# A change to a kernel

A Trainium2 kernel in Tile. Each change is traced through the code before it is run; then its result is given, and at the end why.

## The inputs

From the reference program:

~~~python
D_MODEL = 1024
BATCH = 1
SEQ = 512
DEPTH = 2
POOL_GROUPS = 4
POOL_GROUP_DIM = D_MODEL // 16
POOL_WIDTH = POOL_GROUPS * POOL_GROUP_DIM
POOL_WINDOWS = (2, 4, 8, 16)
MLA_HEADS = 8
MLA_NOPE_DIM = D_MODEL // 16
MLA_ROPE_DIM = D_MODEL // 32
MLA_V_DIM = D_MODEL // 16
MLA_Q_RANK = 3 * D_MODEL // 8
MLA_KV_RANK = D_MODEL // 4
MLA_QK_DIM = MLA_NOPE_DIM + MLA_ROPE_DIM
MLA_WIDTH = MLA_HEADS * MLA_V_DIM
ROPE_THETA = 10000.0
Q_BLOCK = 128
LRU_WIDTH = D_MODEL // 4
LRU_HEADS = 4
LRU_HEAD_DIM = LRU_WIDTH // LRU_HEADS
CONV_WIDTH = 4
LRU_C = 8.0
N_BRANCH = 3
D_FF = 4 * D_MODEL
EPS = 1e-6
IN_POOL_END = POOL_WIDTH
IN_Q_END = IN_POOL_END + MLA_Q_RANK
IN_KV_END = IN_Q_END + MLA_KV_RANK + MLA_ROPE_DIM
IN_LRU_END = IN_KV_END + LRU_WIDTH
IN_COLS = IN_LRU_END + N_BRANCH * D_MODEL
HEAD_DIM = 128
BLOCK = 128
GRID_W = 64
NEG_INF = -1e30
RET_HEADS = D_MODEL // 256
RET_DK = 128
RET_DV = 256
RET_CHUNK = 128
RET_THETA = 10000.0
SWA_HEADS = D_MODEL // HEAD_DIM
def setup_inputs(seed=0):
    out = dict(first_inputs(seed))
    for name, value in second_inputs(seed + 1).items():
        if name != "x":
            out[name + "_2"] = value
    return out
def setup_inputs(seed=0):
    import zlib
    import numpy as np
    out = dict(_drawn_inputs(seed))
    spreads = {}
    factors = {'g_q': 8.0,
     'g_kv': 4.527,
     'b_lru_a': 8.0,
     'b_lru_x': 8.0,
     'b_gate': 8.0,
     'ret_norm_2': 2.884,
     'swa_q_norm_2': 8.0,
     'swa_k_norm_2': 8.0,
     'swa_sink_2': 8.0,
     'ax_q_norm_2': 8.0,
     'ax_k_norm_2': 8.0}
    for name, (base, spread) in spreads.items():
        noise = np.random.default_rng([zlib.crc32(name.encode()), seed]).standard_normal(out[name].shape)
        drawn = base * np.exp(spread * noise) if base else spread * noise
        out[name] = __import__('jax').numpy.asarray(drawn.astype(out[name].dtype))
    for name, factor in factors.items():
        out[name] = (out[name] * factor).astype(out[name].dtype)
    return out
~~~

## The kernel

This version passes the check below. Parts that the changes do not touch are left out, as marked.

~~~python
import contextlib
import math
import numpy as np
import concourse.bass as bass
import concourse.tile as tile
from concourse import mybir
F32 = mybir.dt.float32
F32R = mybir.dt.float32r
AF = mybir.ActivationFunctionType
ALU = mybir.AluOpType
AX = mybir.AxisListType
S = 512
D = 1024
P = 128
KD = D // P
FF = 4 * D
KF = FF // P
NB = S // P
EPS = 1e-6
NEG = -1e30
HM = 8
QK = 96
QR = 384
KVR = 256
ROPE = 32
POOL0, QL0, KV0, KR0, LRU0, GATE0 = 0, 256, 640, 896, 928, 1184
RH = 4
SWH = 8
GW = 64
AHEAD = 3
def _rng(a, n=P):
    return tuple(range(a, a + n))
def _gemm(name, l, cols, k0=0, nk=KD):
    return [(name, l, _rng((k0 + k) * P), tuple(cols)) for k in range(nk)]
def _pairs(cols):
    return tuple(tuple(cols[i:i + P]) for i in range(0, len(cols), P))
def slab_ckv(l, i):
    return _gemm("w_in", l, _rng(KV0 + P * i))
def slab_kr(l):
    kr = list(range(KR0, KR0 + 32))
    sw = kr[16:] + kr[:16]
    return _gemm("w_in", l, kr + sw + kr + sw)
def slab_in(l, c0):
    return _gemm("w_in", l, _rng(c0))
def q_cols(h):
    nope = list(range(h * QK, h * QK + 64))
    rp = list(range(h * QK + 64, h * QK + 96))
    sw = rp[16:] + rp[:16]
    return nope + rp + sw if h % 2 == 0 else rp + sw + nope
def slab_qup(l, n):
    out = []
    for t in range(8 * n, 8 * n + 8):
        h, k = divmod(t, 3)
        out.append(("w_q_up", l, _rng(k * P), tuple(q_cols(h))))
    return out
def slab_kn(l):
    out = []
    for j in range(HM // 2):
        cols = _rng(2 * j * P, 64) + _rng((2 * j + 1) * P, 64)
        for k in range(2):
            out.append(("w_kv_up", l, _rng(k * P), cols))
    return out
def slab_v(l):
    out = []
    for k in range(2):
        for j in range(4):
            cols = _rng(2 * j * P + 64, 64) + _rng((2 * j + 1) * P + 64, 64)
            out.append(("w_kv_up", l, _rng(k * P), cols))
    return out
def slab_diag(l):
    out = []
    for name in ("w_pool_grp", "w_lru_a", "w_lru_x"):
        for c in range(2):
            out.append((name, (l, 2 * c), "diag", None))
    return out + [None, None]
def slab_cat_a(l, n):
    out = []
    for d in (2 * n, 2 * n + 1):
        for k in range(2):
            out.append(("w_pool_proj", l, _rng(k * P), _rng(d * P)))
        for k in range(2):
            out.append(("w_lru_proj", l, _rng(k * P), _rng(d * P)))
    return out
def slab_cat_b(l, n):
    return [("w_mla_o", l, _rng(k * P), _rng(d * P)) for d in (2 * n, 2 * n + 1) for k in range(4)]
def slab_tok(name, l, c0, half):
    out = []
    for k in range(4 * half, 4 * half + 4):
        for j in range(2):
            out.append((name, l, _rng(k * P), _rng(c0 + j * P)))
    return out
def slab_out(name, l, k0, n):
    return [(name, l, _rng((k0 + k) * P), _rng(d * P)) for d in (2 * n, 2 * n + 1) for k in range(4)]
def ax_cols(c0):
    return [c0 + i for i in list(range(0, 32)) + list(range(64, 96)) + list(range(32, 64)) + list(range(96, 128))]
def ffn_plan(n1, n2, l):
    out = [_gemm(n1, l, _rng(f * P)) for f in range(9)]
    nf = 9
    for g in range(KF // 8):
        for d in range(KD):
            out.append(_gemm(n2, l, _rng(d * P), k0=8 * g))
            if nf < KF:
                out.append(_gemm(n1, l, _rng(nf * P)))
                nf += 1
    return out
R_Q, R_K, R_V, R_G, S_Q, S_K, S_V = 0, 512, 1024, 2048, 3072, 4096, 4352
# ... lines 107 to 151 left out
def vec_plan():
    at, n = {}, 0
    for name, w in (
        ("g_mix", 16), ("g_ffn", 16), ("g_q", 6), ("g_kv", 4), ("pool_scale", 4), ("conv_w", 16), ("conv_b", 4),
        ("b_lru_a", 4), ("b_lru_x", 4), ("b_gate", 48), ("g_final", 8), ("norm_mix_2", 16), ("norm_mlp_2", 16),
        ("ret_norm_2", 8), ("swa_q_norm_2", 1), ("swa_k_norm_2", 1), ("ax_q", 1), ("ax_k", 1),
        ("sink", 8), ("soft", 12),
    ):
        at[name] = n
        n += w
    return at, n
def const_tables():
    f = np.float32
    def angles(pos, dim, theta=10000.0):
        inv = f(theta) ** (-np.arange(0, dim, 2, dtype=f) / f(dim))
        return (pos.astype(f)[None, :] * inv.astype(f)[:, None]).astype(f)
# ... lines 168 to 170 left out
    rc, rs = np.concatenate([c, c]), np.concatenate([-s, s])
# ... lines 172 to 196 left out
    ret = np.concatenate([np.tile(np.cos(a), (2, 1)), np.concatenate([np.sin(a), -np.sin(a)])], axis=1)
    ar, ac = angles(pos // GW, 64), angles(pos % GW, 64)
    a = np.concatenate([ar, ac])
    ax = np.concatenate([np.tile(np.cos(a), (2, 1)), np.concatenate([np.sin(a), -np.sin(a)])], axis=1)
# ... lines 201 to 204 left out
def build(tc, a, upto=None):
    nc = tc.nc
    plan = slab_plan()
    V, NV = vec_plan()
    es = contextlib.ExitStack()
    def pool(name, bufs, stack=es, **kw):
        if kw.get("space") is None:
            kw["reuse_waits"] = "tile"
        return stack.enter_context(tc.tile_pool(name=name, bufs=bufs, **kw))
# ... lines 214 to 217 left out
    nrm = pool("nrm", 1)
    psp = pool("ps", 1, space=bass.MemoryType.PSUM)
    dram = pool("dr", 1, space=bass.MemoryType.DRAM)
    def ps(tag):
        t = psp.tile([P, S], F32, name="ps_" + tag, tag=tag, bufs={"acc": 4, "s": 2, "tr": 1, "o": 1}[tag])
        return t
    vec = cpool.tile([P, NV], F32, name="vec")
    nc.sync.dma_start(vec, a["vec"])
    def vc(name, i=0, n=1):
        return vec[:, V[name] + i:V[name] + i + n]
    slabs = {}
    pos = [0, 0]
    def fetch():
        i = pos[0]
        if i >= len(plan):
            return
        pos[0] += 1
        w = rawp.tile([P, 8, P], F32, name="w")
        nc.sync.dma_start(w, a["w"][i])
        h = hip.tile([P, 8, P], F32R, name="h")
        nc.scalar.activation(h, w, AF.Copy)
        lo = lop.tile([P, 8, P], F32R, name="lo")
        nc.vector.tensor_sub(lo, w, h.bitcast(F32))
        slabs[i] = (h, lo)
    def slab(want):
        i = pos[1]
        assert plan[i] == want, (i, plan[i][0], want[0])
        pos[1] += 1
        while pos[0] < min(len(plan), i + 1 + AHEAD):
            fetch()
        return slabs.pop(i)
    def mm3(out, w, x, first, last):
        nc.tensor.matmul(out, w[0], x[0], start=first, stop=False)
        nc.tensor.matmul(out, w[0], x[1], start=False, stop=False)
        nc.tensor.matmul(out, w[1], x[0], start=False, stop=last)
    def mul(out, x, y, eng=None):
        (eng or nc.vector).tensor_mul(out, x, y)
    def add(out, x, y, eng=None):
        (eng or nc.vector).tensor_add(out, x, y)
    def stt(out, x, s, y, op0=ALU.mult, op1=ALU.mult):
        nc.vector.scalar_tensor_tensor(out, x, s, y, op0=op0, op1=op1)
    def split(hi, lo, src, scale=None):
        if scale is None:
            nc.scalar.activation(hi, src, AF.Copy)
            nc.vector.tensor_sub(lo, src, hi.bitcast(F32))
        else:
            nc.scalar.activation(hi, src, AF.Copy, scale=scale)
            stt(lo, src, scale, hi.bitcast(F32), op1=ALU.subtract)
    onesf = cpool.tile([P, P], F32, name="onesf")
    nc.vector.memset(onesf, 1.0)
    ones = cpool.tile([P, P], F32R, name="ones")
    nc.vector.tensor_copy(ones, onesf)
    ident = cpool.tile([P, P], F32, name="ident")
    nc.sync.dma_start(ident, a["cst"][:, 3 * S:3 * S + P])
    xh = cpool.tile([P, KD, S], F32R, name="xh")
    xl = cpool.tile([P, KD, S], F32R, name="xl")
    def gemm(w, acc=None, k0=0, nk=KD, x=None):
        acc = acc if acc is not None else ps("acc")
        for k in range(nk):
            xx = (xh[:, k], xl[:, k]) if x is None else x(k)
            mm3(acc, (w[0][:, k0 + k], w[1][:, k0 + k]), xx, k == 0, k == nk - 1)
        return acc
    class Sum:
        def __init__(self, tag="ssq"):
            self.s = nrm.tile([P, S], F32, name=tag)
            self.n = 0
        def add(self, src, scale=None):
            dst = self.s if self.n == 0 else nrm.tile([P, S], F32, name="sq")
            if scale is None:
                nc.scalar.activation(dst, src, AF.Square)
            else:
                nc.scalar.activation(dst, src, AF.Square, scale=scale)
            if self.n:
                add(self.s, self.s, dst, nc.gpsimd)
            self.n += 1
        def spread(self):
            sp = nrm.tile([P, 2, S], F32R, name="ssp", bufs=1)
            split(sp[:, 0], sp[:, 1], self.s)
            t = ps("acc")
            nc.tensor.matmul(t, ones, sp[:, 0], start=True, stop=False)
            nc.tensor.matmul(t, ones, sp[:, 1], start=False, stop=True)
            return t
        def r2(self, n):
            t = self.spread()
            m = nrm.tile([P, S], F32, name="m")
            nc.vector.tensor_scalar(m, t, 1.0 / n, EPS, op0=ALU.mult, op1=ALU.add)
            r = nrm.tile([P, S], F32, name="r2b", bufs=2)
            nc.vector.reciprocal(r, m)
            return m, r
    def rsqrt(y, m, r, t):
        nc.scalar.activation(y, r, AF.Sqrt)
        nc.scalar.activation(t, y, AF.Square)
        stt(t, t, -0.5, m)
        stt(y, t, 1.5, y, op0=ALU.add)
        return y
    def root(mr, name="rb"):
        y = nrm.tile([P, S], F32, name=name)
        return rsqrt(y, mr[0], mr[1], nrm.tile([P, S], F32, name="sq"))
    def split_x(d, src, g):
        split(xh[:, d], xl[:, d], src, g)
    soft = cpool.tile([P, 12], F32, name="soft")
    soft4 = cpool.tile([P, 8], F32, name="soft4")
    with tc.tile_pool(name="sf", bufs=1) as sf:
        v = vc("soft", 0, 12)
        T = {n: sf.tile([P, 12], F32, name="sf_" + n) for n in ("ab", "e", "t", "w", "w2", "p")}
        stt(T["ab"], v, -1.0, v, op1=ALU.max)
        nc.scalar.activation(T["e"], T["ab"], AF.Exp, scale=-1.0)
        nc.vector.tensor_scalar_add(T["t"], T["e"], 2.0)
        nc.vector.reciprocal(T["t"], T["t"])
        mul(T["w"], T["e"], T["t"])
        mul(T["w2"], T["w"], T["w"])
        nc.vector.memset(T["p"], 1.0 / 21.0)
        mul(T["p"], T["p"], T["w2"])
        for k in range(9, 0, -1):
            stt(T["p"], T["p"], 1.0 / (2 * k + 1), T["w2"], op0=ALU.add)
        stt(T["p"], T["p"], 1.0, T["w"], op0=ALU.add)
        nc.vector.tensor_scalar(T["t"], v, -1.0, 0.0, op0=ALU.mult, op1=ALU.max)
        stt(soft, T["p"], 2.0, T["t"], op1=ALU.add)
    nc.vector.tensor_scalar_mul(soft4[:, 0:4], soft[:, 0:4], -8.0)
    nc.vector.tensor_scalar_mul(soft4[:, 4:8], soft[:, 0:4], 8.0)
    def ffn(n1, n2, l, xs, r2b, after):
        with contextlib.ExitStack() as st:
            yp = pool("y", 18, st)
            tp = pool("ft", 2, st)
            ys = {}
            def ff1(f):
                acc = gemm(slab(_gemm(n1, l, _rng(f * P))))
                t = tp.tile([P, S], F32, name="t")
                nc.scalar.activation(t, acc, AF.Relu)
                yf = tp.tile([P, S], F32, name="yf")
                mul(yf, t, t)
                y = yp.tile([P, 2, S], F32R, name="y")
                nc.scalar.activation(y[:, 0], t, AF.Square)
                nc.vector.tensor_sub(y[:, 1], yf, y[:, 0].bitcast(F32))
                ys[f] = y
            def ff2(g, d):
                w = slab(_gemm(n2, l, _rng(d * P), k0=8 * g))
                acc = gemm(w, x=lambda k: (ys[8 * g + k][:, 0], ys[8 * g + k][:, 1]))
                t = tp.tile([P, S], F32, name="t2")
                mul(t, acc, r2b)
                add(xs[d], xs[d], t, None if g == KF // 8 - 1 else nc.gpsimd)
            for f in range(9):
                ff1(f)
            nf = 9
            for g in range(KF // 8):
                for d in range(KD):
                    ff2(g, d)
                    if nf < KF:
                        ff1(nf)
                        nf += 1
                    if g == KF // 8 - 1:
                        after(d)
    xd = dram.tile([P, KD, S], F32, name="xd")
    md = dram.tile([P, KD, S], F32, name="md")
    def mixer1(l, rb, xsrc, xs, mkpool):
        outer, late = contextlib.ExitStack(), contextlib.ExitStack()
        latp = pool("lat", 1, late)
        ckv, qlat, vt = [], [], []
        tabq = []
        for nm in ("tabqe", "tabqo"):
            tabq.append(latp.tile([P, S], F32, name=nm))
        maskt = latp.tile([P, S], F32, name="maskt")
        nc.sync.dma_start(maskt, a["cst"][:, 2 * S:3 * S])
        kp = latp.tile([P, 2, 2, S], F32R, name="kp")
        xx = lambda t: (lambda k: (t[k][:, 0], t[k][:, 1]))
        with contextlib.ExitStack() as st:
            ap = pool("pa", 1, st)
            cnt = ap.tile([P, 2, 17], F32, name="cnt")
            nc.sync.dma_start(cnt, a["cst"][:, 3 * S + 2 * P:].rearrange("p (c s) -> p c s", c=2))
            sel = ap.tile([P, P], F32, name="sel")
            nc.sync.dma_start(sel, a["cst"][:, 3 * S + P:3 * S + 2 * P])
            for j in range(2):
                nc.sync.dma_start(tabq[j], a["cst"][:, j * S:(j + 1) * S])
            def t(name="t", bufs=6):
                return ap.tile([P, S], F32, name=name, tag="t", bufs=8)
            def pair(name, bufs):
                return ap.tile([P, 2, S], F32R, name=name, bufs=bufs)
            PAD = 16
            us = []
            for i in range(4):
                u = ap.tile([P, PAD + S], F32, name="u", bufs=4)
                nc.gpsimd.memset(u[:, 0:PAD], 0.0)
                acc = gemm(slab(slab_in(l, (LRU0, LRU0 + P, POOL0, POOL0 + P)[i])))
                mul(u[:, PAD:], acc, rb)
                us.append(u)
            wd = slab(slab_diag(l))
            lru, poolo = [], []
            cs, rs, iis = [], [], []
            for c in range(2):
                u = us[c]
                wv = lambda j: vc("conv_w", l * 8 + c * 4 + j)
                f = t("cv")
                nc.vector.tensor_scalar(f, u[:, PAD:], wv(3), vc("conv_b", 2 * l + c), op0=ALU.mult, op1=ALU.add)
                for j in range(3):
                    stt(f, u[:, PAD - 3 + j:PAD - 3 + j + S], wv(j), f, op1=ALU.add)
                cp = pair("cp", 2)
                split(cp[:, 0], cp[:, 1], f)
                cs.append((f, cp))
            for c in range(2):
                f, cp = cs[c]
                for j, (lst, nm) in enumerate(((rs, "b_lru_a"), (iis, "b_lru_x"))):
                    acc = ps("acc")
                    jj = 2 + 2 * j + c
                    mm3(acc, (wd[0][:, jj], wd[1][:, jj]), (cp[:, 0], cp[:, 1]), True, True)
                    g = t("ri")
                    nc.scalar.activation(g, acc, AF.Sigmoid, bias=vc(nm, 2 * l + c))
                    lst.append(g)
            for c in range(2):
                f, r, ii = cs[c][0], rs[c], iis[c]
                i4 = 2 * l + c
                th, av, w1 = t("th"), t("av"), t("w1")
                nc.scalar.activation(th, r, AF.Tanh, scale=soft4[:, 4 + i4:5 + i4])
                nc.scalar.activation(av, r, AF.Exp, scale=soft4[:, i4:i4 + 1])
                mul(w1, av, av)
                stt(th, w1, 1.0, th, op0=ALU.add)
                nc.scalar.activation(th, th, AF.Sqrt)
                mul(ii, ii, f)
                mul(ii, ii, th)
                nc.vector.tensor_tensor_scan(f, av, ii, 0.0, op0=ALU.mult, op1=ALU.add)
                lp = pair("lp", 2)
                split(lp[:, 0], lp[:, 1], f)
                lru.append(lp)
            for c in range(2):
                u = us[2 + c]
                cur, sh = u, 1
                res = {}
                n_lv = 2 if c == 0 else 4
                for lv in range(n_lv):
                    nx = ap.tile([P, PAD + S], F32, name="sh", bufs=3)
                    nc.gpsimd.memset(nx[:, 0:PAD], 0.0)
                    lo_p = 64 if lv == n_lv - 1 else 0
                    add(nx[lo_p:, PAD:], cur[lo_p:, PAD:], cur[lo_p:, PAD - sh:PAD - sh + S])
                    if lv == n_lv - 2:
                        low = nx
# ... lines 452 to 459 left out
                acc = ps("acc")
# ... lines 461 to 464 left out
            def latent(keys, gname, n, out, deferred):
                zs, sq = [], Sum()
                for i, k in enumerate(keys):
                    acc = gemm(slab(k))
                    z = ap.tile([P, S], F32, name="z", bufs=4)
                    mul(z, acc, rb)
                    zs.append(z)
                    sq.add(z)
                return zs, sq
            zs, sq = latent([slab_ckv(l, i) for i in range(2)], "g_kv", 2, ckv, False)
            rkv = root(sq.r2(KVR), "rk")
            for i in range(2):
                f = t("cn")
                stt(f, zs[i], vc("g_kv", 2 * l + i), rkv)
                pr = latp.tile([P, 2, S], F32R, name="ckv", bufs=2)
# ... lines 480 to 486 left out
            acc = ps("acc")
# ... lines 488 to 492 left out
            for i in range(3):
                pr = latp.tile([P, 2, S], F32R, name="qlat", bufs=3)
# ... lines 495 to 514 left out
        oT = [otp.tile([P, 2, S], F32R, name="oT", bufs=4) for _ in range(HM // 2)]
        zg = []
        with contextlib.ExitStack() as st:
# ... lines 518 to 520 left out
            for b in range(NB):
                acc = ps("acc")
# ... lines 523 to 529 left out
                pr = bp.tile([P, 2, S], F32R, name="vt", bufs=4)
# ... lines 531 to 534 left out
            for h in range(HM):
# ... lines 536 to 542 left out
                    acc = ps("acc")
# ... lines 544 to 547 left out
                acc = ps("acc")
                for k in range(3):
                    mm3(acc, qw[3 * h + k], xx(qlat)(k), k == 0, k == 2)
                f = bp.tile([P, S], F32, name="qf", bufs=1)
                mul(f, acc, tabq[e])
                q = bp.tile([P, 2, S], F32R, name="q", bufs=2)
                split(q[:, 0], q[:, 1], f)
                mx = bp.tile([P, NB], F32, name="mx", bufs=3)
                sm = bp.tile([P, NB], F32, name="sm", bufs=3)
                pt = []
                for b in range(NB):
# ... lines 559 to 565 left out
                    p = bp.tile([P, S], F32, name="p", bufs=5)
# ... lines 567 to 576 left out
                for kb in range(NB):
                    tr = ps("tr")
                    for b in range(kb, NB):
                        nc.tensor.transpose(tr[:, b * P:(b + 1) * P], pt[b][:, kb * P:(kb + 1) * P], ident)
                    pr = bp.tile([P, 2, S], F32R, name="pt", bufs=3)
# ... lines 582 to 594 left out
                z = xsp.tile([P, S], F32, name="zg", bufs=8)
# ... lines 596 to 598 left out
        with contextlib.ExitStack() as st:
            cp_ = pool("pc", 1, st)
            mg = []
            for d in range(KD):
                if d % 2 == 0:
                    wc = slab(slab_cat_b(l, d // 2))
                m0 = cp_.tile([P, S], F32, name="m0", bufs=3)
# ... lines 606 to 608 left out
                f = cp_.tile([P, S], F32, name="mf", bufs=3)
                mul(f, zg[d], yacc)
                add(f, f, m0)
                pr = cp_.tile([P, 2, S], F32R, name="mg", bufs=8)
                split(pr[:, 0], pr[:, 1], f)
                mg.append(pr)
            sq = Sum()
            for d in range(KD):
                xt = cp_.tile([P, S], F32, name="xt", bufs=3)
                nc.sync.dma_start(xt, xsrc[:, d])
                acc = gemm(slab(_gemm("w_out", l, _rng(d * P))), x=xx(mg))
                xs.append(xsp.tile([P, S], F32, name="zg", bufs=8))
                add(xs[d], acc, xt)
                split_x(d, xs[d], vc("g_ffn", 8 * l + d))
                sq.add(xs[d])
        outer.close()
        return sq.r2(D)
    def outproj(name, k0, ps_, xs, after=None):
        for n in range(4):
            w = slab(slab_out(name, 0, k0, n))
            for i in range(2):
                d = 2 * n + i
                acc = gemm(w, k0=4 * i, nk=4, x=lambda k: (ps_[k][:, 0], ps_[k][:, 1]))
                add(xs[d], xs[d], acc)
                if after:
                    after(d)
    def token_cols(dst, rb):
        for b in range(NB):
            t = nrm.tile([P, P], F32, name="tk", bufs=1)
            nc.vector.tensor_tensor_reduce(out=t, in0=rb[:, b * P:(b + 1) * P], in1=ident, op0=ALU.mult,
                                           op1=ALU.add, scale=1.0, scalar=0.0, accum_out=dst[:, b:b + 1])
    def values(sp, name, c0, rt, mk):
        w0, w1 = slab(slab_tok(name, 0, c0, 0)), slab(slab_tok(name, 0, c0, 1))
        out = []
        for b in range(NB):
            acc = ps("acc")[:, 0:256]
            for k in range(KD):
                w = (w0, w1)[k // 4]
                kk = 2 * (k % 4)
                wk = [w[i][:, kk:kk + 2].rearrange("p a b -> p (a b)") for i in range(2)]
                x0, x1 = xh[:, k, b * P:(b + 1) * P], xl[:, k, b * P:(b + 1) * P]
                nc.tensor.matmul(acc, x0, wk[0], start=k == 0, stop=False)
                nc.tensor.matmul(acc, x0, wk[1], start=False, stop=False)
                nc.tensor.matmul(acc, x1, wk[0], start=False, stop=k == KD - 1)
            v = mk()
            split(v[:, 0], v[:, 1], acc, rt[:, b:b + 1])
            out.append(v)
        return out
    def rope(mp, acc, tabs, out=None):
        t1 = mp.tile([P, S], F32, name="rp1", tag="rp", bufs=4)
        t2 = mp.tile([P, S], F32, name="rp2", tag="rp", bufs=4)
        mul(t1, acc, tabs[0])
        mul(t2[0:64], acc[64:P], tabs[1][64:P])
        mul(t2[64:P], acc[0:64], tabs[1][0:64])
        add(t1, t1, t2, nc.gpsimd)
        return t1
    def kscale(mp, acc, rb, r2b):
        sq = Sum()
        sq.add(acc)
        t = sq.spread()
        m = mp.tile([P, S], F32, name="ksc", bufs=1)
        stt(m, t, 1.0 / P, r2b)
        nc.vector.tensor_scalar_add(m, m, EPS)
        r, y, t = (mp.tile([P, S], F32, name="p", bufs=5) for _ in range(3))
        nc.vector.reciprocal(r, m)
        rsqrt(y, m, r, t)
        mul(m, y, rb)
        return m
    def qstats(mp, st_ps, i, acc):
        f = mp.tile([P, S], F32, name="qsf", bufs=1)
        nc.scalar.activation(f, acc, AF.Square)
        sp = mp.tile([P, 2, S], F32R, name="qsp", bufs=1)
        split(sp[:, 0], sp[:, 1], f)
        for b in range(NB):
            o = st_ps[:, 8 * i + 2 * b:8 * i + 2 * b + 2]
            nc.tensor.matmul(o, sp[:, 0, b * P:(b + 1) * P], ones[:, 0:2], start=True, stop=False)
            nc.tensor.matmul(o, sp[:, 1, b * P:(b + 1) * P], ones[:, 0:2], start=False, stop=True)
    def qscale(mp, st_ps, rt, r2t):
        qs = mp.tile([P, 4, NB], F32, name="qs", bufs=2)
        nc.vector.tensor_copy(qs, st_ps[:, 0:32].rearrange("p (h b t) -> p h b t", h=4, t=2)[:, :, :, 0])
        for i in range(4):
            stt(qs[:, i], qs[:, i], 1.0 / P, r2t)
        nc.vector.tensor_scalar_add(qs, qs, EPS)
        r, y, t = (mp.tile([P, 4, NB], F32, name=n) for n in ("qr", "qy", "qt"))
        nc.vector.reciprocal(r, qs)
        rsqrt(y, qs, r, t)
        for i in range(4):
            stt(qs[:, i], y[:, i], P ** -0.5, rt)
        return qs
    def attend(mp, q, k, v, vcol, qs, bias, sink, oT, near):
        mx = mp.tile([P, NB], F32, name="mx", bufs=3)
        sm = mp.tile([P, NB], F32, name="sm", bufs=3)
        lohi = [(max(0, b - 1) * P, min(NB, b + 2) * P) if near else (0, S) for b in range(NB)]
        pt = []
        for b in range(NB):
# ... lines 704 to 710 left out
            p = mp.tile([P, S], F32, name="p", bufs=5)
            c = slice(b, b + 1)
            if near:
# ... lines 714 to 718 left out
                es = mp.tile([P, 1], F32, name="es", bufs=4)
# ... lines 720 to 730 left out
        for i, kb in enumerate(order):
            b0, b1 = (max(0, kb - 1), min(NB, kb + 2)) if near else (0, NB)
            tr = ps("tr")
            for b in range(b0, b1):
                c = kb * P - lohi[b][0]
                nc.tensor.transpose(tr[:, b * P:(b + 1) * P], pt[b][:, c:c + P], ident)
            pr = mp.tile([P, 2, S], F32R, name="pt", bufs=3)
            c0, c1 = b0 * P, b1 * P
            split(pr[:, 0, c0:c1], pr[:, 1, c0:c1], tr[:, c0:c1])
            f1 = c1
            if i == 0 and c1 < S:
# ... lines 742 to 746 left out
            nc.tensor.matmul(o[:, c0:c1], v0, pr[:, 1, c0:c1], start=False, stop=False)
            nc.tensor.matmul(o[:, c0:c1], v1, pr[:, 0, c0:c1], start=False, stop=i == NB - 1)
        split(oT[:, 0], oT[:, 1], o)
    def even(rb, r2b, xs, finish):
        e = "w_in_even_2"
        outer = contextlib.ExitStack()
        op = pool("eo", 1, outer)
        rt = op.tile([P, 2 * NB], F32, name="rt")
        token_cols(rt[:, 0:NB], rb)
        token_cols(rt[:, NB:], r2b)
        sw = []
        with contextlib.ExitStack() as st:
            mp = pool("sw", 1, st)
            ks = []
            for i in range(2):
                acc = gemm(slab(_gemm(e, 0, _rng(S_K + P * i))))
                m = kscale(mp, acc, rb, r2b)
                f = mp.tile([P, S], F32, name="kf", bufs=1)
                stt(f, acc, vc("swa_k_norm_2"), m)
                k = mp.tile([P, 2, S], F32R, name="k", bufs=2)
                split(k[:, 0], k[:, 1], f)
                ks.append(k)
            vs = values(mp, e, S_V, rt, lambda: mp.tile([P, 2, 256], F32R, name="v", bufs=4))
            for g in range(2):
                qq = []
                st_ps = ps("tr")
                for i in range(4):
                    acc = gemm(slab(_gemm(e, 0, _rng(S_Q + P * (4 * g + i)))))
                    q = mp.tile([P, 2, S], F32R, name="q", bufs=5)
                    split(q[:, 0], q[:, 1], acc, vc("swa_q_norm_2"))
                    qstats(mp, st_ps, i, acc)
                    qq.append(q)
                qs = qscale(mp, st_ps, rt[:, 0:NB], rt[:, NB:])
                for i in range(4):
                    h = 4 * g + i
                    bias = mp.tile([P, 384], F32, name="bias", bufs=2)
                    nc.sync.dma_start(bias, bias_view(h))
                    oT = mp.tile([P, 2, S], F32R, name="soT", bufs=6)
                    attend(mp, qq[i], ks[g], vs, P * g, qs[:, i], bias, vc("sink", h), oT, True)
                    sw.append(oT)
                    if h == 5:
                        outproj("w_out_even_2", 8, sw[0:4], xs)
            outproj("w_out_even_2", 12, sw[4:8], xs)
        with contextlib.ExitStack() as st:
            mp = pool("rt", 1, st)
            tab = mp.tile([P, 2, S], F32, name="tab")
            nc.sync.dma_start(tab, a["rope_ret"].rearrange("p (c s) -> p c s", c=2))
            for i in range(2):
                mul(tab[:, i], tab[:, i], rb)
            ys = []
            for h in range(RH):
                qk = []
                for c0 in (R_Q, R_K):
                    acc = gemm(slab(_gemm(e, 0, _rng(c0 + P * h))))
                    f = rope(mp, acc, (tab[:, 0], tab[:, 1]))
                    t = mp.tile([P, 2, S], F32R, name="rqk", bufs=3)
                    split(t[:, 0], t[:, 1], f)
                    qk.append(t)
                vs = values(mp, e, R_V + 256 * h, rt, lambda: mp.tile([P, 2, 256], F32R, name="rv", bufs=5))
                gs = []
                for i in range(2):
                    acc = gemm(slab(_gemm(e, 0, _rng(R_G + 256 * h + P * i))))
                    f = mp.tile([P, S], F32, name="gs", bufs=2)
# ... lines 810 to 812 left out
                dt = mp.tile([P, 896], F32, name="dt", bufs=1)
# ... lines 814 to 816 left out
                for jb in range(NB):
# ... lines 818 to 820 left out
                    f = mp.tile([P, S], F32, name="sf", bufs=2)
                    c = 384 - P * jb
                    stt(f, s, P ** -0.5, dt[:, c:c + S])
                    pr = mp.tile([P, 2, S], F32R, name="rs", bufs=2)
# ... lines 825 to 830 left out
                for i in range(2):
                    f = mp.tile([P, S], F32, name="of", bufs=2)
                    nc.scalar.activation(f, os_[i], AF.Copy)
                    sq.add(f)
                    of.append(f)
                rr = root(sq.r2(256), "rk")
                for i in range(2):
                    stt(of[i], of[i], vc("ret_norm_2", 2 * h + i), rr)
                    mul(of[i], of[i], gs[i])
                    y = mp.tile([P, 2, S], F32R, name="ry", bufs=5)
                    split(y[:, 0], y[:, 1], of[i])
                    ys.append(y)
                if h % 2:
                    outproj("w_out_even_2", 2 * (h - 1), ys[2 * (h - 1):2 * (h + 1)], xs, finish if h == 3 else None)
        outer.close()
    def odd(rb, r2b, xs, finish):
        o = "w_in_odd_2"
        with contextlib.ExitStack() as st:
            mp = pool("ax", 1, st)
            rt = mp.tile([P, 2 * NB], F32, name="rt")
            token_cols(rt[:, 0:NB], rb)
            token_cols(rt[:, NB:], r2b)
            tab = mp.tile([P, 2, S], F32, name="tab")
            nc.sync.dma_start(tab, a["rope_ax"].rearrange("p (c s) -> p c s", c=2))
            tk = [mp.tile([P, S], F32, name="p", bufs=5) for _ in range(2)]
            for i in range(2):
                nc.vector.tensor_scalar_mul(tk[i], tab[:, i], vc("ax_k"))
            for i in range(2):
                nc.vector.tensor_scalar_mul(tab[:, i], tab[:, i], vc("ax_q"))
            ks = []
            for i in range(2):
                acc = gemm(slab(_gemm(o, 0, ax_cols(D + P * i))))
                f = rope(mp, acc, tk)
                m = kscale(mp, acc, rb, r2b)
                mul(f, f, m)
                k = mp.tile([P, 2, S], F32R, name="k", bufs=2)
                split(k[:, 0], k[:, 1], f)
                ks.append(k)
            vs = values(mp, o, D + 256, rt, lambda: mp.tile([P, 2, 256], F32R, name="v", bufs=4))
            oTs = []
            for g in range(2):
                qq = []
                st_ps = ps("tr")
                for i in range(4):
                    acc = gemm(slab(_gemm(o, 0, ax_cols(P * (4 * g + i)))))
                    f = rope(mp, acc, (tab[:, 0], tab[:, 1]))
                    q = mp.tile([P, 2, S], F32R, name="q", bufs=5)
                    split(q[:, 0], q[:, 1], f)
                    qstats(mp, st_ps, i, acc)
                    qq.append(q)
                qs = qscale(mp, st_ps, rt[:, 0:NB], rt[:, NB:])
                if g == 1:
                    outproj("w_out_odd_2", 0, oTs[0:4], xs)
                for i in range(4):
                    oT = mp.tile([P, 2, S], F32R, name="aoT", bufs=5)
                    attend(mp, qq[i], ks[g], vs, P * g, qs[:, i], None, None, oT, False)
                    oTs.append(oT)
            outproj("w_out_odd_2", 4, oTs[4:8], xs, finish)
    dd = dram.tile([RH, P, 896], F32, name="dd")
    bd = dram.tile([SWH, P * 511], F32, name="bd")
    def bias_view(h):
        return bd[h, 127:127 + 510 * P].rearrange("(p c) -> p c", c=510)[:, 0:384]
    def tables():
        with contextlib.ExitStack() as st:
            tp = pool("tb", 1, st)
            df = tp.tile([P, 896], F32, name="df")
            nc.sync.dma_start(df, a["diff"])
            oh = tp.tile([33, 511], F32, name="oh")
            nc.sync.dma_start(oh, a["onehot"])
            t5 = tp.tile([33, SWH], F32, name="t5")
            nc.sync.dma_start(t5, a["t5"])
            for h in range(RH):
                f, g = tp.tile([P, 896], F32, name="df1", bufs=2), tp.tile([P, 896], F32, name="df2", bufs=2)
                nc.vector.tensor_scalar(f, df, 0.0, soft[:, 4 + h:5 + h], op0=ALU.max, op1=ALU.mult)
                nc.vector.tensor_scalar(g, df, 0.0, soft[:, 8 + h:9 + h], op0=ALU.min, op1=ALU.mult)
                nc.vector.tensor_sub(f, g, f)
                nc.scalar.activation(f, f, AF.Exp)
                nc.sync.dma_start(dd[h], f)
            for h in range(SWH):
                lt = tp.tile([33, P], F32, name="lt", bufs=2)
                nc.vector.tensor_scalar_mul(lt, onesf[0:33], t5[:, h:h + 1])
                acc = ps("tr")
                nc.tensor.matmul(acc[:, 0:511], lt, oh, start=True, stop=True)
                f = tp.tile([P, 511], F32, name="bt", bufs=2)
                nc.scalar.activation(f, acc[:, 0:511], AF.Copy)
                nc.sync.dma_start(bd[h].rearrange("(p c) -> p c", c=511), f)
    out = a["out"]
    def dump(xs):
        for d in range(KD):
            nc.sync.dma_start(out[:, d], xs[d])
    sq = Sum()
    with tc.tile_pool(name="x0", bufs=4) as x0:
        for d in range(KD):
            xt = x0.tile([P, S], F32, name="x0t")
            nc.sync.dma_start(xt, a["xT"][:, d])
            split_x(d, xt, vc("g_mix", d))
            sq.add(xt)
    mr = sq.r2(D)
    xsrc = a["xT"]
    for l in range(2):
        rb = root(mr)
        stx = contextlib.ExitStack()
        xs = []
        _, r2b = mixer1(l, rb, xsrc, xs, lambda: pool("xs%d" % l, 1, es if l == 1 else stx, side="right"))
        if l == 0:
            tables()
        if upto == ("mix", l):
            dump(xs)
            stx.close()
            es.close()
            return
        sq = Sum()
        if l == 0:
            def after(d):
                nc.sync.dma_start(xd[:, d], xs[d])
                split_x(d, xs[d], vc("g_mix", 8 + d))
                sq.add(xs[d])
            ffn("w_ff1", "w_ff2", l, xs, r2b, after)
            stx.close()
            xsrc = xd
            mr = sq.r2(D)
        else:
            gg = cpool.tile([P, KD], F32, name="gg")
            mul(gg, vc("g_final", 0, 8), vc("norm_mix_2", 0, 8))
            sg = Sum("rk")
            def after(d):
                split_x(d, xs[d], gg[:, d:d + 1])
                sq.add(xs[d])
                sg.add(xs[d], vc("g_final", d))
            ffn("w_ff1", "w_ff2", l, xs, r2b, after)
        if upto == ("ffn", l):
            dump(xs)
            es.close()
            return
    mr = sq.r2(D)
    r1b = root(mr, "ssq")
    t = sg.spread()
    m = nrm.tile([P, S], F32, name="m")
    stt(m, t, 1.0 / D, mr[1])
    nc.vector.tensor_scalar_add(m, m, EPS)
    r2b = nrm.tile([P, S], F32, name="r2b", bufs=2)
    nc.vector.reciprocal(r2b, m)
    rb = root((m, r2b))
    mul(r2b, r2b, mr[1])
    mul(rb, rb, r1b)
    for d in range(KD):
        stt(xs[d], xs[d], vc("g_final", d), r1b)
    if upto == "block1":
        dump(xs)
        es.close()
        return
    for l in range(2):
        sq = Sum()
        def finish(d):
            split_x(d, xs[d], vc("norm_mlp_2", 8 * l + d))
            sq.add(xs[d])
        (even if l == 0 else odd)(rb, r2b, xs, finish)
        _, r2f = sq.r2(D)
        if upto == ("mix2", l):
            dump(xs)
            es.close()
            return
        if l == 0:
            sq2 = Sum()
            def after(d):
                split_x(d, xs[d], vc("norm_mix_2", 8 + d))
                sq2.add(xs[d])
        else:
            def after(d):
                nc.sync.dma_start(out[:, d], xs[d])
        ffn("w_mlp_up_2", "w_mlp_down_2", l, xs, r2f, after)
        if upto == ("ffn2", l):
            dump(xs)
            es.close()
            return
        if l == 0:
            mr = sq2.r2(D)
            rb, r2b = root(mr), mr[1]
    assert pos[1] == len(plan)
    es.close()
def _chunks(v):
    return v.reshape(-1, P).T
def device_inputs(inp):
# ... lines 1014 to 1017 left out
    for i, sl in enumerate(plan):
        for j, b in enumerate(sl):
            if b is None:
                continue
            name, l, rows, cols = b
# ... lines 1023 to 1033 left out
    V, NV = vec_plan()
    vec = np.zeros((P, NV), np.float32)
    def put(name, val):
        vec[:, V[name]:V[name] + val.shape[1]] = val
# ... lines 1038 to 1052 left out
def kernel(**inputs):
# ... lines 1054 to 1057 left out
    args = {n: nc.dram_tensor(n, v.shape, mybir.dt.from_np(v.dtype), kind="ExternalInput").ap()
            for n, v in arrays.items()}
    args["out"] = nc.dram_tensor("out", (P, KD, S), F32, kind="ExternalOutput").ap()
# ... lines 1061 to 1066 left out
~~~

## The check

Each version is built for the chip and then run in the instruction-level simulator with its race detector on. The run must end, and the outputs must be finite and agree with the reference within bounds. A version can fail by a data race, a semaphore race, a deadlock, NaN or inf, wrong values, a read of memory that it has not written, or a refusal by the build. The simulator fills memory that was never written with NaN and refuses most reads of bytes that still belong to an earlier tile. Tile gives a tile its slot at its first write; tiles of one tag take their slots in the order in which the code first writes them, while other ready work may be reordered; a deadlock over slots is found when the kernel is built.

## Change 1, to the kernel above

~~~diff
--- before.py
+++ after.py
@@ -277,6 +277,13 @@
             xx = (xh[:, k], xl[:, k]) if x is None else x(k)
             mm3(acc, (w[0][:, k0 + k], w[1][:, k0 + k]), xx, k == 0, k == nk - 1)
         return acc
+    def gemm2(w0, w1):
+        accs = [ps("acc"), ps("acc")]
+        for ks in (range(KD - 1), (KD - 1,)):
+            for acc, w in zip(accs, (w0, w1)):
+                for k in ks:
+                    mm3(acc, (w[0][:, k], w[1][:, k]), (xh[:, k], xl[:, k]), k == 0, k == KD - 1)
+        return accs
     class Sum:
         def __init__(self, tag="ssq"):
             self.s = nrm.tile([P, S], F32, name=tag)
@@ -335,13 +342,14 @@
         stt(soft, T["p"], 2.0, T["t"], op1=ALU.add)
     nc.vector.tensor_scalar_mul(soft4[:, 0:4], soft[:, 0:4], -8.0)
     nc.vector.tensor_scalar_mul(soft4[:, 4:8], soft[:, 0:4], 8.0)
-    def ffn(n1, n2, l, xs, r2b, after):
+    def ffn(n1, n2, l, xs, sq, after):
         with contextlib.ExitStack() as st:
             yp = pool("y", 18, st)
             tp = pool("ft", 2, st)
             ys = {}
-            def ff1(f):
-                acc = gemm(slab(_gemm(n1, l, _rng(f * P))))
+            def ff1(f, acc=None):
+                if acc is None:
+                    acc = gemm(slab(_gemm(n1, l, _rng(f * P))))
                 t = tp.tile([P, S], F32, name="t")
                 nc.scalar.activation(t, acc, AF.Relu)
                 yf = tp.tile([P, S], F32, name="yf")
@@ -356,8 +364,12 @@
                 t = tp.tile([P, S], F32, name="t2")
                 mul(t, acc, r2b)
                 add(xs[d], xs[d], t, None if g == KF // 8 - 1 else nc.gpsimd)
+            w0 = slab(_gemm(n1, l, _rng(0)))
+            accs = gemm2(w0, slab(_gemm(n1, l, _rng(P))))
             for f in range(9):
-                ff1(f)
+                ff1(f, accs[f] if f < 2 else None)
+                if f == 2:
+                    _, r2b = sq.r2(D)
             nf = 9
             for g in range(KF // 8):
                 for d in range(KD):
@@ -369,7 +381,7 @@
                         after(d)
     xd = dram.tile([P, KD, S], F32, name="xd")
     md = dram.tile([P, KD, S], F32, name="md")
-    def mixer1(l, rb, xsrc, xs, mkpool):
+    def mixer1(l, getr, xsrc, xs, mkpool):
         outer, late = contextlib.ExitStack(), contextlib.ExitStack()
         latp = pool("lat", 1, late)
         ckv, qlat, vt = [], [], []
@@ -394,11 +406,18 @@
                 return ap.tile([P, 2, S], F32R, name=name, bufs=bufs)
             PAD = 16
             us = []
+            w0 = slab(slab_in(l, LRU0))
+            accs = gemm2(w0, slab(slab_in(l, LRU0 + P)))
             for i in range(4):
                 u = ap.tile([P, PAD + S], F32, name="u", bufs=4)
                 nc.gpsimd.memset(u[:, 0:PAD], 0.0)
-                acc = gemm(slab(slab_in(l, (LRU0, LRU0 + P, POOL0, POOL0 + P)[i])))
-                mul(u[:, PAD:], acc, rb)
+                acc = accs[i] if i < 2 else gemm(slab(slab_in(l, POOL0 + P * (i - 2))))
+                if i == 2:
+                    rb = getr()
+                    for j in range(2):
+                        mul(us[j][:, PAD:], accs[j], rb)
+                if i >= 2:
+                    mul(u[:, PAD:], acc, rb)
                 us.append(u)
             wd = slab(slab_diag(l))
             lru, poolo = [], []
@@ -422,18 +441,23 @@
                     g = t("ri")
                     nc.scalar.activation(g, acc, AF.Sigmoid, bias=vc(nm, 2 * l + c))
                     lst.append(g)
+            ths, avs = [], []
             for c in range(2):
-                f, r, ii = cs[c][0], rs[c], iis[c]
-                i4 = 2 * l + c
-                th, av, w1 = t("th"), t("av"), t("w1")
-                nc.scalar.activation(th, r, AF.Tanh, scale=soft4[:, 4 + i4:5 + i4])
-                nc.scalar.activation(av, r, AF.Exp, scale=soft4[:, i4:i4 + 1])
-                mul(w1, av, av)
-                stt(th, w1, 1.0, th, op0=ALU.add)
-                nc.scalar.activation(th, th, AF.Sqrt)
-                mul(ii, ii, f)
-                mul(ii, ii, th)
-                nc.vector.tensor_tensor_scan(f, av, ii, 0.0, op0=ALU.mult, op1=ALU.add)
+                th = t("th")
+                nc.scalar.activation(th, rs[c], AF.Tanh, scale=soft4[:, 4 + 2 * l + c:5 + 2 * l + c])
+                ths.append(th)
+            for c in range(2):
+                av = t("av")
+                nc.scalar.activation(av, rs[c], AF.Exp, scale=soft4[:, 2 * l + c:2 * l + c + 1])
+                avs.append(av)
+                mul(rs[c], av, av)
+                stt(ths[c], rs[c], 1.0, ths[c], op0=ALU.add)
+                mul(iis[c], iis[c], cs[c][0])
+            for c in range(2):
+                nc.scalar.activation(ths[c], ths[c], AF.Sqrt)
+                mul(iis[c], iis[c], ths[c])
+                f = cs[c][0]
+                nc.vector.tensor_tensor_scan(f, avs[c], iis[c], 0.0, op0=ALU.mult, op1=ALU.add)
                 lp = pair("lp", 2)
                 split(lp[:, 0], lp[:, 1], f)
                 lru.append(lp)
@@ -622,7 +646,7 @@
                 split_x(d, xs[d], vc("g_ffn", 8 * l + d))
                 sq.add(xs[d])
         outer.close()
-        return sq.r2(D)
+        return sq
     def outproj(name, k0, ps_, xs, after=None):
         for n in range(4):
             w = slab(slab_out(name, 0, k0, n))
@@ -674,18 +698,18 @@
         rsqrt(y, m, r, t)
         mul(m, y, rb)
         return m
-    def qstats(mp, st_ps, i, acc):
+    def qstats(mp, qs, i, acc):
+        st_ps = ps("s")
         f = mp.tile([P, S], F32, name="qsf", bufs=1)
         nc.scalar.activation(f, acc, AF.Square)
         sp = mp.tile([P, 2, S], F32R, name="qsp", bufs=1)
         split(sp[:, 0], sp[:, 1], f)
         for b in range(NB):
-            o = st_ps[:, 8 * i + 2 * b:8 * i + 2 * b + 2]
+            o = st_ps[:, 2 * b:2 * b + 2]
             nc.tensor.matmul(o, sp[:, 0, b * P:(b + 1) * P], ones[:, 0:2], start=True, stop=False)
             nc.tensor.matmul(o, sp[:, 1, b * P:(b + 1) * P], ones[:, 0:2], start=False, stop=True)
-    def qscale(mp, st_ps, rt, r2t):
-        qs = mp.tile([P, 4, NB], F32, name="qs", bufs=2)
-        nc.vector.tensor_copy(qs, st_ps[:, 0:32].rearrange("p (h b t) -> p h b t", h=4, t=2)[:, :, :, 0])
+        nc.vector.tensor_copy(qs[:, i], st_ps[:, 0:2 * NB].rearrange("p (b t) -> p b t", t=2)[:, :, 0])
+    def qscale(mp, qs, rt, r2t):
         for i in range(4):
             stt(qs[:, i], qs[:, i], 1.0 / P, r2t)
         nc.vector.tensor_scalar_add(qs, qs, EPS)
@@ -747,10 +771,13 @@
             nc.tensor.matmul(o[:, c0:c1], v0, pr[:, 1, c0:c1], start=False, stop=False)
             nc.tensor.matmul(o[:, c0:c1], v1, pr[:, 0, c0:c1], start=False, stop=i == NB - 1)
         split(oT[:, 0], oT[:, 1], o)
-    def even(rb, r2b, xs, finish):
+    def even(getr, xs, finish):
         e = "w_in_even_2"
         outer = contextlib.ExitStack()
         op = pool("eo", 1, outer)
+        w0 = slab(_gemm(e, 0, _rng(S_K)))
+        accs = gemm2(w0, slab(_gemm(e, 0, _rng(S_K + P))))
+        rb, r2b = getr()
         rt = op.tile([P, 2 * NB], F32, name="rt")
         token_cols(rt[:, 0:NB], rb)
         token_cols(rt[:, NB:], r2b)
@@ -759,7 +786,7 @@
             mp = pool("sw", 1, st)
             ks = []
             for i in range(2):
-                acc = gemm(slab(_gemm(e, 0, _rng(S_K + P * i))))
+                acc = accs[i]
                 m = kscale(mp, acc, rb, r2b)
                 f = mp.tile([P, S], F32, name="kf", bufs=1)
                 stt(f, acc, vc("swa_k_norm_2"), m)
@@ -769,14 +796,14 @@
             vs = values(mp, e, S_V, rt, lambda: mp.tile([P, 2, 256], F32R, name="v", bufs=4))
             for g in range(2):
                 qq = []
-                st_ps = ps("tr")
+                qs = mp.tile([P, 4, NB], F32, name="qs", bufs=2)
                 for i in range(4):
                     acc = gemm(slab(_gemm(e, 0, _rng(S_Q + P * (4 * g + i)))))
                     q = mp.tile([P, 2, S], F32R, name="q", bufs=5)
                     split(q[:, 0], q[:, 1], acc, vc("swa_q_norm_2"))
-                    qstats(mp, st_ps, i, acc)
+                    qstats(mp, qs, i, acc)
                     qq.append(q)
-                qs = qscale(mp, st_ps, rt[:, 0:NB], rt[:, NB:])
+                qs = qscale(mp, qs, rt[:, 0:NB], rt[:, NB:])
                 for i in range(4):
                     h = 4 * g + i
                     bias = mp.tile([P, 384], F32, name="bias", bufs=2)
@@ -843,8 +870,11 @@
                 if h % 2:
                     outproj("w_out_even_2", 2 * (h - 1), ys[2 * (h - 1):2 * (h + 1)], xs, finish if h == 3 else None)
         outer.close()
-    def odd(rb, r2b, xs, finish):
+    def odd(getr, xs, finish):
         o = "w_in_odd_2"
+        w0 = slab(_gemm(o, 0, ax_cols(D)))
+        accs = gemm2(w0, slab(_gemm(o, 0, ax_cols(D + P))))
+        rb, r2b = getr()
         with contextlib.ExitStack() as st:
             mp = pool("ax", 1, st)
             rt = mp.tile([P, 2 * NB], F32, name="rt")
@@ -859,7 +889,7 @@
                 nc.vector.tensor_scalar_mul(tab[:, i], tab[:, i], vc("ax_q"))
             ks = []
             for i in range(2):
-                acc = gemm(slab(_gemm(o, 0, ax_cols(D + P * i))))
+                acc = accs[i]
                 f = rope(mp, acc, tk)
                 m = kscale(mp, acc, rb, r2b)
                 mul(f, f, m)
@@ -870,15 +900,15 @@
             oTs = []
             for g in range(2):
                 qq = []
-                st_ps = ps("tr")
+                qs = mp.tile([P, 4, NB], F32, name="qs", bufs=2)
                 for i in range(4):
                     acc = gemm(slab(_gemm(o, 0, ax_cols(P * (4 * g + i)))))
                     f = rope(mp, acc, (tab[:, 0], tab[:, 1]))
                     q = mp.tile([P, 2, S], F32R, name="q", bufs=5)
                     split(q[:, 0], q[:, 1], f)
-                    qstats(mp, st_ps, i, acc)
+                    qstats(mp, qs, i, acc)
                     qq.append(q)
-                qs = qscale(mp, st_ps, rt[:, 0:NB], rt[:, NB:])
+                qs = qscale(mp, qs, rt[:, 0:NB], rt[:, NB:])
                 if g == 1:
                     outproj("w_out_odd_2", 0, oTs[0:4], xs)
                 for i in range(4):
@@ -925,13 +955,12 @@
             nc.sync.dma_start(xt, a["xT"][:, d])
             split_x(d, xt, vc("g_mix", d))
             sq.add(xt)
-    mr = sq.r2(D)
     xsrc = a["xT"]
+    getr = lambda sq=sq: root(sq.r2(D))
     for l in range(2):
-        rb = root(mr)
         stx = contextlib.ExitStack()
         xs = []
-        _, r2b = mixer1(l, rb, xsrc, xs, lambda: pool("xs%d" % l, 1, es if l == 1 else stx, side="right"))
+        sqf = mixer1(l, getr, xsrc, xs, lambda: pool("xs%d" % l, 1, es if l == 1 else stx, side="right"))
         if l == 0:
             tables()
         if upto == ("mix", l):
@@ -945,10 +974,10 @@
                 nc.sync.dma_start(xd[:, d], xs[d])
                 split_x(d, xs[d], vc("g_mix", 8 + d))
                 sq.add(xs[d])
-            ffn("w_ff1", "w_ff2", l, xs, r2b, after)
+            ffn("w_ff1", "w_ff2", l, xs, sqf, after)
             stx.close()
             xsrc = xd
-            mr = sq.r2(D)
+            getr = lambda sq=sq: root(sq.r2(D))
         else:
             gg = cpool.tile([P, KD], F32, name="gg")
             mul(gg, vc("g_final", 0, 8), vc("norm_mix_2", 0, 8))
@@ -957,35 +986,32 @@
                 split_x(d, xs[d], gg[:, d:d + 1])
                 sq.add(xs[d])
                 sg.add(xs[d], vc("g_final", d))
-            ffn("w_ff1", "w_ff2", l, xs, r2b, after)
+            ffn("w_ff1", "w_ff2", l, xs, sqf, after)
         if upto == ("ffn", l):
             dump(xs)
             es.close()
             return
-    mr = sq.r2(D)
-    r1b = root(mr, "ssq")
-    t = sg.spread()
-    m = nrm.tile([P, S], F32, name="m")
-    stt(m, t, 1.0 / D, mr[1])
-    nc.vector.tensor_scalar_add(m, m, EPS)
-    r2b = nrm.tile([P, S], F32, name="r2b", bufs=2)
-    nc.vector.reciprocal(r2b, m)
-    rb = root((m, r2b))
-    mul(r2b, r2b, mr[1])
-    mul(rb, rb, r1b)
-    for d in range(KD):
-        stt(xs[d], xs[d], vc("g_final", d), r1b)
-    if upto == "block1":
-        dump(xs)
-        es.close()
-        return
+    def getr2(sq=sq):
+        mr = sq.r2(D)
+        r1b = root(mr, "ssq")
+        t = sg.spread()
+        m = nrm.tile([P, S], F32, name="m")
+        stt(m, t, 1.0 / D, mr[1])
+        nc.vector.tensor_scalar_add(m, m, EPS)
+        r2b = nrm.tile([P, S], F32, name="r2b", bufs=2)
+        nc.vector.reciprocal(r2b, m)
+        rb = root((m, r2b))
+        mul(r2b, r2b, mr[1])
+        mul(rb, rb, r1b)
+        for d in range(KD):
+            stt(xs[d], xs[d], vc("g_final", d), r1b)
+        return rb, r2b
     for l in range(2):
         sq = Sum()
         def finish(d):
             split_x(d, xs[d], vc("norm_mlp_2", 8 * l + d))
             sq.add(xs[d])
-        (even if l == 0 else odd)(rb, r2b, xs, finish)
-        _, r2f = sq.r2(D)
+        (even if l == 0 else odd)(getr2, xs, finish)
         if upto == ("mix2", l):
             dump(xs)
             es.close()
@@ -998,14 +1024,15 @@
         else:
             def after(d):
                 nc.sync.dma_start(out[:, d], xs[d])
-        ffn("w_mlp_up_2", "w_mlp_down_2", l, xs, r2f, after)
+        ffn("w_mlp_up_2", "w_mlp_down_2", l, xs, sq, after)
         if upto == ("ffn2", l):
             dump(xs)
             es.close()
             return
         if l == 0:
-            mr = sq2.r2(D)
-            rb, r2b = root(mr), mr[1]
+            def getr2(sq2=sq2):
+                mr = sq2.r2(D)
+                return root(mr), mr[1]
     assert pos[1] == len(plan)
     es.close()
 def _chunks(v):
~~~

### Trace

1. The diff, hunk by hunk.
 - `gemm2`: two "acc" PSUM tiles, k 0..6 for each, then k=7 for each.
 - `ffn`: takes `sq` in place of `r2b`; first two slabs go through `gemm2`; `r2b` is made at f==2.
 - `mixer1`: takes `getr`; LRU slabs through `gemm2`; `rb` is made at i==2; the muls into `us[0]`, `us[1]` move there.
 - LRU gate loop: one loop becomes three; uses `ap` tag "t" (`bufs=8`); `w1` is gone and `rs[c]` is overwritten instead.
 - `mixer1` returns `sq` unspread.
 - `qstats`/`qscale`: statistics into a PSUM "s" tile per head, copied to `qs[:, i]`.
 - `even`/`odd`: `gemm2` for the two K slabs, then `getr()`.
 - Driver: `getr`, `getr2` lambdas and closures; the "block1" dump goes.

2. `gemm2`. For acc 0, k=0 gives start=True, k=1..6 neither flag; acc 1 the same; then k=7 of acc 0 with stop=True, k=7 of acc 1. Are two open groups harmful? The Trainium skill's PSUM page says a first matmul clears bits over its own 2 KiB bank only. A [128,512] F32 tile is 2048 bytes, one bank, so the two groups sit in separate banks. The sums are complete: 8 k-steps × 3 matmuls each. Two slabs are held at a time, as `values` holds `w0, w1`.

3. `ffn`. accs take 2 of 4 "acc" slots. f=0: Relu reads accs[0]; f=1: accs[1]; f=2: a gemm, then `sq.r2(D)` takes one more "acc". At most 4 are open. `r2b` is a local of `ffn` read by `ff2`, which first runs after the f loop, so the name is bound before use. `after` writes the new `Sum` only at g == 3, past the r2 read of the old one, so the single "ssq" slot changes hands in order.

4. `mixer1` head. i=0,1: memset of the pads only. i=2: third acc, then `getr()` spreads into a fourth, then `mul(us[j][:, PAD:], accs[j], rb)` for j=0,1, then u 2. `us` already holds two entries there. i=3: a fifth acc, with accs[0] released by its mul. `rb` has its name before `latent` and the later readers use it. No earlier reader of `us[0][:, PAD:]` exists. Closed.

5. LRU gates, the slots. The allocator line is `return ap.tile([P, S], F32, name=name, tag="t", bufs=8)`: every `t(...)` shares 8 slots whatever its name. First writes in the new code order:
 - c loop one: cv0 (slot 1 of 8), cv1 (2).
 - ri tiles: rs0 (3), iis0 (4), rs1 (5), iis1 (6).
 - first new loop: th0 (7), th1 (8), by `nc.scalar.activation(th, rs[c], AF.Tanh, ...)`.
 - second new loop, c=0: `av = t("av")` and `nc.scalar.activation(av, rs[c], AF.Exp, ...)`: a ninth tile.
Question: is one of the eight finished before av0's first write?

6. Each of the eight, with its last accessor in the printed code:
 - cv0: `mul(iis[c], iis[c], cs[c][0])`, then the scan writes it as `f`, and `split(lp...)` reads it. All come after av0.
 - cv1: same, for c=1.
 - rs0: read by the Exp that writes av0, then written by `mul(rs[c], av, av)` and read by `stt(ths[c], rs[c], ...)`. After av0.
 - iis0: `mul(iis[c], ...)` twice and the scan, which reads `avs[c]`. Its last use, the scan for c=0, needs av0.
 - rs1: its Exp writes av1, which comes after av0 in the tag's write order.
 - iis1: used to the scan for c=1, which needs av1.
 - th0: stt with rs0, then Sqrt, then the mul into iis0; its stt needs rs0 = av0·av0.
 - th1: likewise through av1.
No tile releases before av0 is written, and av0 cannot be written until one releases. Reordering of other ready work does not help: c=0 accesses that need no av0, such as `mul(iis[0], iis[0], cv0)`, end no tile's life, since cv0 is still written by the scan; and av1 is the tenth tile, behind av0.

7. Does the same count also refuse the old code? Old: six tiles, then th0 (7), av0 (8), then w1 as the ninth. There the last access of rs0 is the Exp that writes av0, so rs0 is free before `mul(w1, av, av)`, and w1 takes its slot. For c=1, th1 and av1 follow after w1, th0, av0 and iis0 have ended. The old peak is exactly 8, which agrees with bufs=8. It also shows that slots come from any released tile and not by strict rotation: under rotation w1 would need cv0's slot, still live. The new order needs 9 at the Exp and 10 after both. The wait cycle is av0's write → a release → an instruction that reads av0.

8. Remaining places, in short. `even`: accs[0], accs[1], spread of `sq`, spread of `sg` fill four "acc" slots; `kscale` then needs a fifth while accs[0] is still to be read, and the two spread tiles have been read by then, so a slot is free. `odd` uses one fewer.

9. `getr2`. `sq=sq` binds the l=1 FFN sum at definition, so the later `sq = Sum()` does not alter it. `r1b` with tag "ssq" is written after that sum is split and before the second-half `Sum` is first written, so slot order follows writes. `sg` is read by `sg.spread()` before any `root(..., "rk")` in `even`.

10. `qstats`. Columns 0..7 of an "s" tile are written in pairs, each pair start then stop; `st_ps[:, 0:2 * NB]` covers 8 written columns and yields [P, NB] for `qs[:, i]`. `qscale` reads all four rows after the four calls. VectorE reads a single PSUM operand, which is legal. Hidden parts of `attend` and `even` touch "s" elsewhere and are not guessed at.

11. Weighing. The ninth tile of tag "t" in the LRU gates is certain on every schedule, occurs in the first layer, and is met when slots are assigned at build. Nothing printed ahead of it fails. The forecast is a deadlock over the eight slots, reported by the build.

Verdict before the run: it deadlocks (chance of passing: 4 in 100).

### Result

The version deadlocked.

~~~text
DeadlockException: Deadlock detected!
Tile sh_467 (needed by I-468, InstMemset from kernel.py::471) is waiting for a slot of tag 'sh' (without tag= or offset=, a tile's tag is its name) of pool 'pa' (bufs=3); all of that tag's slots are held by sh_441, sh_444, sh_464.
Tile h_496 (needed by I-497, InstActivation from kernel.py::238) is waiting for a slot of tag 'h' (without tag= or offset=, a tile's tag is its name) of pool 'hi' (bufs=4); all of that tag's slots are held by h_225, h_287, h_339, h_371.
Tile w_590 (needed by I-591, InstDMACopy from kernel.py::236) is waiting for a slot of tag 'w' (without tag= or offset=, a tile's tag is its name) of pool 'raw' (bufs=2); all of that tag's slots are held by w_494, w_528.
Tile av_419 (needed by I-420, InstActivation from kernel.py::451) is waiting for a slot of tag 't' of pool 'pa' (bufs=8); all of that tag's slots are held by cv_375, cv_383, ri_395, ri_401, ri_407, ri_413, th_415, th_417.
If the tiles on a line above must be live at the same time, raise bufs= for their tag or give some of them another tag.
  line 1088, in kernel: with tile.TileContext(nc) as tc:
~~~

## Trying a fix

Steps 5 and 6 already found this fault: the message shows av_419 waiting for tag 't' of pool 'pa' (bufs=8), held by cv_375, cv_383, ri_395, ri_401, ri_407, ri_413, th_415 and th_417. The repair has to remove both av tiles, since the second would be a tenth.

~~~diff
--- before.py
+++ after.py
@@ -442,5 +442,5 @@
                     nc.scalar.activation(g, acc, AF.Sigmoid, bias=vc(nm, 2 * l + c))
                     lst.append(g)
-            ths, avs = [], []
+            ths = []
             for c in range(2):
                 th = t("th")
@@ -448,15 +448,14 @@
                 ths.append(th)
             for c in range(2):
-                av = t("av")
-                nc.scalar.activation(av, rs[c], AF.Exp, scale=soft4[:, 2 * l + c:2 * l + c + 1])
-                avs.append(av)
-                mul(rs[c], av, av)
-                stt(ths[c], rs[c], 1.0, ths[c], op0=ALU.add)
-                mul(iis[c], iis[c], cs[c][0])
+                f = cs[c][0]
+                nc.scalar.activation(rs[c], rs[c], AF.Exp, scale=soft4[:, 2 * l + c:2 * l + c + 1])
+                mul(iis[c], iis[c], f)
+                mul(f, rs[c], rs[c])
+                stt(ths[c], f, 1.0, ths[c], op0=ALU.add)
             for c in range(2):
                 nc.scalar.activation(ths[c], ths[c], AF.Sqrt)
                 mul(iis[c], iis[c], ths[c])
                 f = cs[c][0]
-                nc.vector.tensor_tensor_scan(f, avs[c], iis[c], 0.0, op0=ALU.mult, op1=ALU.add)
+                nc.vector.tensor_tensor_scan(f, rs[c], iis[c], 0.0, op0=ALU.mult, op1=ALU.add)
                 lp = pair("lp", 2)
                 split(lp[:, 0], lp[:, 1], f)
~~~

The gates now need two cv, four ri and two th tiles, exactly eight. Tanh reads rs[c] before Exp overwrites it; f is multiplied into iis[c] before it holds the square, and the scan overwrites f later. The arithmetic and the activation grouping stay, and no space is added. The waits on sh_467, h_496 and w_590 likely follow from av_419. The remaining risk is a second fault in left-out lines or in the later moved statistics. Chance of passing: 87 in 100.

The patched version passed the check.

The run confirms that removing both av tiles ends the wait; the patched version was not run on a chip. It cures the fault with the Tanh, Exp, Sqrt grouping kept. It gives up a little freedom: `mul(f, rs[c], rs[c])` has to follow `mul(iis[c], iis[c], f)`. "The repair has to remove both av tiles" is too strong: the message itself offers "raise bufs=", and nine slots would do by a count of the printed lines, though not run. "The second would be a tenth" holds only for the order of first writes: rs0 ends before av1's write, so av1 would be the ninth live tile. Still, with eight slots av0 is one too many here.

## Why change 1 failed

The rule comes from the check's terms and the message: a tile needs a free slot of its tag at its first write, and tiles of one tag are first written in code order. A write never starts when every slot it could take is freed only by instructions that depend on that write or on a later tile of the same tag. Before the change the first Exp was the last use of its `r`, so the scratch tile `w1` found a freed slot.

On a chip. The build stops while the instructions are being ordered, so no program exists and nothing reaches a chip.

The trace in hindsight. The forecast was right, and by the real cause. Steps 5 and 6 decided it.

Step 7 is false in "10 after both". After av0, `stt(ths[c], rs[c], 1.0, ths[c], op0=ALU.add)` ends rs0 before av1's write, so 9 tiles are live: cv0, cv1, iis0, iis1, rs1, th0, th1, av0, av1.

The patched version keeps `gemm2`, the moved r2 calls and the per-head "s" tiles and passes, so the doubts of steps 2 to 4 and 8 to 10 close for the check, the unseen "s" uses of step 10 included. The `sh`, `h` and `w` waits went away with the one on tag "t", which fits knock-on stalls.

To carry over. When a loop over a shared-tag pool is split into phases, or a scratch tile is replaced by reusing an input, recount the tiles live at each first write: a tile whose last use moved past that write no longer frees its slot in time for it.
